# A change to a kernel

A Trainium2 kernel in raw Bass. Each change is traced through the code before it is run; then its result is given, and at the end why.

## The inputs

From the reference program:

~~~python
D_MODEL = 1024
BATCH = 1
SEQ = 256
DEPTH = 2
DEC_BATCH = 8
DEC_SEQ = 1
PAST_LEN = 1024
PAGE_SIZE = 128
CONV_W = D_MODEL // 4
CONV_K = 31
POOL_W = D_MODEL // 4
POOL_WINDOWS = (2, 4, 8, 16)
POOL_GROUPS = len(POOL_WINDOWS)
POOL_GW = POOL_W // POOL_GROUPS
POOL_BUF = max(POOL_WINDOWS) - 1
HEAD_DIM = 64
ATTN_W = D_MODEL - CONV_W - POOL_W
N_HEADS = ATTN_W // HEAD_DIM
N_KV_HEADS = 2
IDX_HEADS = 4
IDX_DIM = 64
INDEX_TOPK = 256
ROPE_THETA = 500000.0
ROPE_FRAC = 4
Q_BLOCK = 128
D_FF = 2816
D_MIX = CONV_W + POOL_W + ATTN_W
NORM_EPS = 1e-6
IN_SPLITS = (2 * CONV_W, POOL_W, ATTN_W, N_KV_HEADS * HEAD_DIM, N_KV_HEADS * HEAD_DIM,
             IDX_HEADS * IDX_DIM, IDX_DIM, IDX_HEADS)
D_IN = sum(IN_SPLITS)
kernel_name = 'hymba_conv_pool_dsa_decoder_step'
~~~

The reference program's inputs, by name, type and shape:

~~~text
x_prompt: float32 [1, 256, 1024]
x_sample: float32 [8, 1, 1024]
cache_k: float32 [2, 80, 128, 2, 64]
cache_v: float32 [2, 80, 128, 2, 64]
cache_kidx: float32 [2, 80, 128, 64]
state_conv: float32 [2, 8, 30, 256]
state_pool: float32 [2, 8, 15, 256]
page_table: int32 [8, 8]
ffn1_norm_pre: float32 [2, 1024]
ffn1_w_gate: float32 [2, 1024, 2816]
ffn1_w_up: float32 [2, 1024, 2816]
ffn1_w_down: float32 [2, 2816, 1024]
ffn1_norm_post: float32 [2, 1024]
mix_norm_pre: float32 [2, 1024]
w_in: float32 [2, 1024, 1860]
conv_dw: float32 [2, 31, 256]
conv_dw_bias: float32 [2, 256]
conv_ln_gain: float32 [2, 256]
conv_ln_bias: float32 [2, 256]
conv_pw: float32 [2, 256, 256]
pool_w: float32 [2, 4, 64, 64]
pool_scale: float32 [2, 256]
w_out: float32 [2, 1024, 1024]
mix_norm_post: float32 [2, 1024]
ffn2_norm_pre: float32 [2, 1024]
ffn2_w_gate: float32 [2, 1024, 2816]
ffn2_w_up: float32 [2, 1024, 2816]
ffn2_w_down: float32 [2, 2816, 1024]
ffn2_norm_post: float32 [2, 1024]
~~~

## The kernel

This version passes the check below. Parts that the changes do not touch are left out, as marked.

~~~python
from contextlib import ExitStack
import numpy as np
import concourse.bass as bass
from concourse import mybir
F32, F32R, I32 = mybir.dt.float32, mybir.dt.float32r, mybir.dt.int32
AL = mybir.AluOpType
ACT = mybir.ActivationFunctionType
AX = mybir.AxisListType
D, DFF, DEPTH = 1024, 2816, 2
NP, NB = 256, 8
NT = NP + NB
KD, KF = D // 128, DFF // 128
HD, NH, IH = 64, 8, 4
PAGE, NPG = 128, 8
PAST = PAGE * NPG
TOPK_P, TOPK_S = 64, 256
CK, PB = 31, 15
EPS = 1e-6
SCALE = HD ** -0.5
U_FFN = 3 * KF
N_IN, N_OUT = 16, 8
U_MIX = U_FFN
U_FFN2 = U_MIX + N_IN + N_OUT
UNITS = U_FFN2 + U_FFN
RAW, SPLIT, KV = 6, 3, 4
TAIL = 3
PRE1, POST1, PREM, POSTM, PRE2, POST2, PRE1N = (8 * i for i in range(7))
DW = 56
DWB, LNG, LNB, PSC = DW + 2 * CK, DW + 2 * CK + 2, DW + 2 * CK + 4, DW + 2 * CK + 6
NPAR = PSC + 2
C_ID, C_PERM, C_DUP, C_DUPP, C_SWAP, C_ONE = (128 * i for i in range(6))
C_COS = 768
C_SIN = C_COS + NT
C_CNT = C_SIN + NT
C_CA0 = C_CNT + 2 * NT
C_CA1 = C_CA0 + 128
C_WIM = C_CA1 + 256
C_WXM = C_WIM + 32
C_OWN = C_WXM + 128
NCONST = C_OWN + 128
SHIFTS = (27, 23, 19, 15, 11, 7, 3, 0)
NS = PAST + 1
BIG = 1e30
TAKEN = -2e38
SIGNALS = dict(
    w_hi=UNITS, w_lo=UNITS, unit_done=UNITS,
    gs=2 * KF, silu=2 * KF, us=2 * KF, mid=2 * KF, h_hi=2 * KF, h_lo=2 * KF,
    y_done=14, y_out=24, sq_post=24, mm_post=24, rms_post=3, y_new=24, h_new=24,
    x_hi=24, x_lo=24, sq_pre=24, mm_pre=24, rms_pre=3, rstd=3,
    chunk=15, perm=8, rope=8, wi_t=1, wi_mask=1, wi_x=1, wi_w=1, swap=1, lq=1,
    idx_p=4, idx_relu=4, v_t=1, v_nat=1, count=8, digit=8, conv_s=1, idx_d=1, idx_dr=1, idx_s=1, idx_x=1, pool_c=1,
    mask_p=1, mask_s=1, la=1,
    s_p=4, s_masked=4, p_exp=4, p_norm=4, p_t=8, p_tc=8, o_p=4, o_hi=4, o_lo=4,
    s_s=1, s_smax=1, p_sexp=1, p_snorm=1, p_st=1, p_stc=1, k_used=8, v_used=8, o_sc=1, o_st=1, o_ms=1,
    o_shi=1, o_slo=1, dg=1,
    tanh=2, glu=2, tap=CK, conv=CK, c_sum=1, c_cent=1, c_sq=1, c_var=1, c_rms=1, c_norm=1, c_silu=1,
    c_hi=1, c_lo=1, c_out=1, c_ohi=1, c_olo=1,
    pool_x=1, pool_y=1, pl_hi=1, pl_lo=1, pl_ohi=1, pl_olo=1,
    step=400, pstep=60, astep=40,
)
FIRST = dict(w_hi=3, w_lo=3, x_hi=8, x_lo=8, sq_pre=8, mm_pre=8, rms_pre=1, rstd=1,
             unit_done=1, gs=1, us=1, mid=1, h_lo=1)
def build(nc, xT, wts, par, cst, ptab, digits, kT, vC, kxT, scT, spT,
          yT, okT, ovT, okiT, ocP, ocS, opP, opS):
    ctx = ExitStack()
    with ctx:
        at = [nc.sbuf_base + 64 - nc.sbuf_base % 64]
        def place(name, shape, dt, where=at):
            n = 4 * int(np.prod(shape[1:]))
            t = nc.alloc_sbuf_tensor_at(name, shape, dt, offset=where[0])
            where[0] += -(-n // 32) * 32
            assert where[0] <= nc.sbuf_usable_end, (name, where[0])
            return t
        raw = place("raw", [128, RAW, 1024], F32)
        w_hi = place("w_hi", [128, SPLIT, 1024], F32R)
        w_lo = place("w_lo", [128, SPLIT, 1024], F32R)
        h = place("h", [128, KD, NT], F32)
        x_hi = place("x_hi", [128, KD, NT], F32R)
        y_at, vx_at = [at[0]], [at[0] - 4 * KD * NT]
        x_lo = place("x_lo", [128, KD, NT], F32R)
# ... lines 81 to 90 left out
        sq = place("sq", [128, KD, NT], F32)
# ... lines 92 to 96 left out
        rstd = place("rstd", [128, NT], F32)
        junk = place("junk", [128, 8], F32)
        pars = place("pars", [128, NPAR], F32)
# ... lines 100 to 106 left out
        LA = place("LA", [128, NB, 64], F32)
        LQ = place("LQ", [128, 4, 32], F32)
# ... lines 109 to 118 left out
        X = place("X", [128, NS], F32, s1)
# ... lines 120 to 131 left out
        Z = place("Z", [128, NS], F32)
# ... lines 133 to 167 left out
        PS = ctx.enter_context(nc.psum_tensor("PS", [128, 8, 512], F32))
        sem = {n: ctx.enter_context(nc.semaphore(n)) for n in SIGNALS}
        raw_full = [ctx.enter_context(nc.semaphore(f"raw_full{i}")) for i in range(RAW)]
        kv_full = [ctx.enter_context(nc.semaphore(f"kv_full{i}")) for i in range(KV)]
        result = ctx.enter_context(nc.semaphore("result"))
        vx_full = ctx.enter_context(nc.semaphore("vx_full"))
        vx_late = ctx.enter_context(nc.semaphore("vx_late"))
        setup, inputs, tables, pars_full, kx_full, state_full, stored = (
            ctx.enter_context(nc.semaphore(n))
# ... lines 177 to 179 left out
        ones = con[:, C_ONE:C_ONE + 128]
        def at_layer(L, name, k):
            return L * SIGNALS[name] + (k + FIRST.get(name, 0))
        ffn_loop = (KF - 1) // 3
        @block.sync
        def _(sp):
            def unit(n, i=0):
                if not isinstance(i, int) or n >= RAW:
                    sp.wait_ge(sem["w_hi"], i * RAW + (n - RAW + 1))
                    sp.wait_ge(sem["w_lo"], i * RAW + (n - RAW + 1))
                src = wts[n] if isinstance(i, int) else \
                    wts[bass.ds(i * RAW + n, 1)].rearrange("a p n -> p (a n)")
                sp.dma_start(raw[:, n % RAW, :], src).then_inc(raw_full[n % RAW], 16)
            def page(n):
                return sp.value_load(tab[0:1, n:n + 1] if isinstance(n, int) else tab[0:1, bass.ds(n, 1)], min_val=0, max_val=kT.shape[1] - 1)
            def cache(src, L, b, g, at):
                sp.dma_start(kv[:, b % KV, bass.ds(g * PAGE, PAGE)] if not isinstance(g, int) else
                             kv[:, b % KV, g * PAGE:g * PAGE + PAGE],
                             src[L, bass.ds(at, 1)].rearrange("b p n -> (b p) n")) \
                    .then_inc(kv_full[b % KV], 16)
            def batch(src, L, b, places, name, k):
                sp.wait_ge(sem[name], at_layer(L, name, k))
                for g in range(NPG):
                    cache(src, L, b, g, places[g])
            def first_values(L, b, places):
                for g in range(NPG):
                    sp.dma_start(vx[:, b, g * PAGE:g * PAGE + PAGE],
                                 vC[L, bass.ds(places[b][g], 1)].rearrange("b p n -> (b p) n")).then_inc(vx_full, 16)
            sp.dma_start(pars[:, :], par[0]).then_inc(inputs, 16)
            sp.dma_start(h[:, :, :], xT).then_inc(inputs, 16)
            sp.dma_start(con[:, C_ONE:C_COS], cst[:, C_ONE:C_COS]).then_inc(inputs, 16)
            for n in range(4):
                unit(n)
            sp.dma_start(con[:, 0:C_ONE], cst[:, 0:C_ONE]).then_inc(tables, 16)
            sp.dma_start(con[:, C_COS:], cst[:, C_COS:]).then_inc(tables, 16)
            sp.dma_start(tab[:, :], ptab).then_inc(tables, 16)
            sp.dma_start(radi[:, 0:len(SHIFTS)], digits).then_inc(tables, 16)
            for n in range(4, RAW):
                unit(n)
            sp.wait_ge(tables, 64)
            for L in range(DEPTH):
                n = L * UNITS + RAW
# ... lines 222 to 240 left out
                places = {b: [page(g + b * NPG) for g in range(NPG)] for b in (*range(KV, NB), 0, 1)}
                sp.wait_ge(sem["unit_done"], at_layer(L, "unit_done", U_MIX + N_IN - 1))
                first_values(L, 0, places)
                for b in range(KV, NB):
# ... lines 245 to 251 left out
                last = (L + 1) * UNITS + (RAW if L + 1 < DEPTH else TAIL)
                with sp.Fori(0, (last - n) // RAW) as i:
                    for j in range(RAW):
                        unit(n + j, i)
                for n in range(last - (last - n) % RAW, last):
                    unit(n)
            for d in range(KD):
                sp.wait_ge(sem["h_new"], at_layer(DEPTH - 1, "h_new", SIGNALS["h_new"] - KD + d + 1))
                sp.dma_start(yT[:, d, :], h[:, d, :]).then_inc(result, 16)
            sp.wait_ge(result, KD * 16)
        def raw_ready(e, L, u, i=0):
            e.wait_ge(raw_full[u % RAW], L * (16 * UNITS // RAW) + i * 16 + 16 * (u // RAW + 1))
        def split_free(e, L, u, i=0):
            e.wait_ge(sem["unit_done"], at_layer(L, "unit_done", i * RAW + (u - SPLIT + 1)))
        @block.scalar
        def _(act):
            def split(L, u, i=0, first=False):
                raw_ready(act, L, u, i)
                if not first:
                    split_free(act, L, u, i)
                act.activation(w_hi[:, u % SPLIT, :], raw[:, u % RAW, :], ACT.Copy).then_inc(sem["w_hi"], 1)
            def warm(i, func):
                act.activation(junk[:, i:i + 1], epsb[:, 0:1], func)
            def pre(L, k0, gain, u):
                for d in range(KD):
                    act.wait_ge(sem["h_new"], at_layer(L, "h_new", k0 + d + 1))
                    act.activation(x_hi[:, d, :], h[:, d, :], ACT.Copy,
                                   scale=pars[:, gain + d:gain + d + 1]).then_inc(sem["x_hi"], 1)
                    act.activation(sq[:, d, :], h[:, d, :], ACT.Square).then_inc(sem["sq_pre"], 1)
                split(L, u)
                act.wait_ge(sem["mm_pre"], at_layer(L, "mm_pre", k0 + KD))
                act.activation(rstd[:, :], PS[:, 7, 0:NT], ACT.Sqrt,
                               scale=1.0 / D, bias=epsb[:, 0:1]).then_inc(sem["rms_pre"], 1)
            def post(L, n, nxt):
                for d in range(KD):
                    if n == 1:
                        act.wait_ge(sem["unit_done"], at_layer(L, "unit_done", U_MIX + N_IN + d + 1))
                    elif d < KD - 1:
                        act.wait_ge(sem["y_done"], at_layer(L, "y_done", 7 * (n // 2) + d + 1))
                    else:
                        act.wait_ge(sem["unit_done"], at_layer(L, "unit_done", U_FFN if n == 0 else UNITS))
                    act.activation(y[:, d, :], PS[:, d, 0:NT], ACT.Copy).then_inc(sem["y_out"], 1)
                split(L, (U_FFN, U_FFN2, UNITS)[n] + 1)
                act.wait_ge(sem["mm_post"], at_layer(L, "mm_post", 8 * n + 8))
                four, at = (1, 0) if n == 1 else (4, 1)
                act.activation(rstd_post[:, :], PS[:, 0, 0:NT], ACT.Sqrt,
                               scale=four / D, bias=epsb[:, at:at + 1]).then_inc(sem["rms_post"], 1)
                pre(L, 8 * n, nxt, (U_FFN, U_FFN2, UNITS)[n] + 2)
                warm(1 + n, ACT.Tanh if n == 0 else ACT.Silu)
            def ffn(L, u0, f0):
                def silu(f, i=0):
                    act.wait_ge(sem["gs"], at_layer(L, "gs", i * 3 + (f0 + f + 1)))
                    act.activation(gs[:, f % 3, :], gs[:, f % 3, :], ACT.Silu).then_inc(sem["silu"], 1)
                def hi(f, k, i=0):
                    act.wait_ge(sem["mid"], at_layer(L, "mid", i * 3 + (f0 + f + 1)))
                    out = h_hi[:, k, :] if isinstance(k, int) else h_hi[:, bass.ds(k, 1), :]
                    act.activation(out, us[:, f % 3, :], ACT.Copy).then_inc(sem["h_hi"], 1)
                silu(0)
                split(L, u0 + 3)
                with act.Fori(0, ffn_loop) as i:
                    for f in range(1, 4):
                        split(L, u0 + 2 * f + 2, i)
                        silu(f, i)
                        split(L, u0 + 2 * f + 3, i)
                        hi(f - 1, i * 3 + (f - 1), i)
                split(L, u0 + 46)
                hi(KF - 1, KF - 1)
                split(L, u0 + 47)
                with act.Fori(0, 3) as i:
                    for k in range(48, 54):
                        split(L, u0 + k, i)
                warm(4 + f0 // KF, ACT.Sqrt)
                split(L, u0 + 66)
            def mixer(L):
                u0 = U_MIX
                taken = [0]
                def taps(n):
                    for k in range(taken[0], taken[0] + n):
                        if k == 0:
                            act.wait_ge(sem["glu"], at_layer(L, "glu", 2))
                        if k >= 2:
                            act.wait_ge(sem["conv"], at_layer(L, "conv", k - 1))
                        for c in range(2):
                            w = DW + CK * c + k
                            ins = act.activation((cv, cg)[k % 2][:, c, 0:NP], gp[:, c, k:k + NP], ACT.Copy,
                                                 scale=pars[:, w:w + 1])
                        ins.then_inc(sem["tap"], 1)
                    taken[0] += n
                def tanh(c):
                    act.wait_ge(sem["chunk"], at_layer(L, "chunk", 5 + 2 * c))
                    act.activation(cg[:, c, :], cg[:, c, :], ACT.Tanh, scale=0.5).then_inc(sem["tanh"], 1)
# ... lines 343 to 359 left out
                act.activation(X[:, 0:PAST], PS[:, 4:6, :].rearrange("p a b -> p (a b)"), ACT.Copy)
                act.activation(X[:, PAST:], PS[:, 6, 0:1], ACT.Copy).then_inc(sem["idx_x"], 1)
                for m in range(10, 12):
                    split(L, u0 + m)
# ... lines 364 to 375 left out
                def exps(j):
                    act.wait_ge(sem["s_masked"], at_layer(L, "s_masked", j + 1))
                    for a in range(2):
                        for b, (lo, hi) in enumerate(((0, 256), (256, 384))):
                            t = sp_[:, j % 2, a, lo:hi]
                            ins = act.activation(t, t, ACT.Exp, scale=SCALE,
                                                 bias=spm[:, j % 2, 2 * a + b:2 * a + b + 1],
                                                 accum_out=sps[:, j % 2, 2 * a + b:2 * a + b + 1])
                    ins.then_inc(sem["p_exp"], 1)
                exps(0)
                for j in range(4):
# ... lines 387 to 390 left out
                    for a in range(2):
                        act.wait_ge(sem["p_t"], at_layer(L, "p_t", 2 * j + a + 1))
                        if j:
                            act.wait_ge(sem["o_p"], at_layer(L, "o_p", j))
                        act.activation(pT[:, a, :], PS[:, (7, 0)[a], 0:384], ACT.Copy).then_inc(sem["p_tc"], 1)
                    act.wait_ge(sem["o_p"], at_layer(L, "o_p", j + 1))
                    act.activation(h_hi[:, 4 + j, 0:NP], PS[:, 1, 0:NP], ACT.Copy).then_inc(sem["o_hi"], 1)
                act.wait_ge(sem["c_cent"], at_layer(L, "c_cent", 1))
                act.activation(csq[:, :, :], cacc[:, :, :], ACT.Square).then_inc(sem["c_sq"], 1)
                act.wait_ge(sem["s_smax"], at_layer(L, "s_smax", 1))
                act.activation(psm[:, :], psm[:, :], ACT.Exp, scale=SCALE,
# ... lines 402 to 405 left out
                act.activation(pTs[:, :, :], PS[:, 7, :].rearrange(
                    "p (a b) -> p a b", a=NPG), ACT.Copy).then_inc(sem["p_stc"], 1)
                act.wait_ge(sem["c_norm"], at_layer(L, "c_norm", 1))
                for c in range(2):
# ... lines 410 to 412 left out
                act.wait_ge(sem["c_silu"], at_layer(L, "c_silu", 1))
                act.activation(cp_hi[:, :, :], cacc[:, :, :], ACT.Copy).then_inc(sem["c_hi"], 1)
                act.wait_ge(sem["pool_y"], at_layer(L, "pool_y", 1))
                act.activation(pl_hi[:, :, :], pw[:, :, :], ACT.Copy).then_inc(sem["pl_hi"], 1)
                act.wait_ge(sem["c_out"], at_layer(L, "c_out", 1))
                act.activation(h_hi[:, 0:2, :], PS[:, 4:6, 0:NT], ACT.Copy).then_inc(sem["c_ohi"], 1)
                act.wait_ge(sem["unit_done"], at_layer(L, "unit_done", u0 + N_IN))
                for c in range(2):
# ... lines 421 to 428 left out
                act.wait_ge(sem["o_ms"], at_layer(L, "o_ms", 1))
                act.activation(h_hi[:, 4:8, NP:], ms[:, :, :], ACT.Copy).then_inc(sem["o_shi"], 1)
                warm(0, ACT.Sqrt)
                for m in range(19, 25):
                    split(L, u0 + m)
            act.wait_ge(inputs, 48)
            act.wait_ge(setup, 1)
            for u in range(TAIL):
                act.wait_ge(raw_full[u], 16)
                act.activation(w_hi[:, u, :], raw[:, u, :], ACT.Copy).then_inc(sem["w_hi"], 1)
            for d in range(KD):
                act.activation(x_hi[:, d, :], h[:, d, :], ACT.Copy,
                               scale=pars[:, PRE1 + d:PRE1 + d + 1]).then_inc(sem["x_hi"], 1)
                act.activation(sq[:, d, :], h[:, d, :], ACT.Square).then_inc(sem["sq_pre"], 1)
            act.wait_ge(sem["mm_pre"], KD)
            act.activation(rstd[:, :], PS[:, 7, 0:NT], ACT.Sqrt, scale=1.0 / D,
                           bias=epsb[:, 0:1]).then_inc(sem["rms_pre"], 1)
            with act.Fori(0, DEPTH) as L:
                ffn(L, 0, 0)
# ... lines 448 to 453 left out
        def _(dve):
            tt, ts, stt = dve.tensor_tensor, dve.tensor_scalar, dve.scalar_tensor_tensor
            def split(L, u, i=0):
                raw_ready(dve, L, u, i)
                split_free(dve, L, u, i)
                dve.wait_ge(sem["w_hi"], L * UNITS + i * RAW + (u + 1))
                tt(w_lo[:, u % SPLIT, :], raw[:, u % RAW, :],
                    w_hi[:, u % SPLIT, :].bitcast(F32), AL.subtract).then_inc(sem["w_lo"], 1)
            def pre_lo(L, k, d, gain):
                dve.wait_ge(sem["x_hi"], at_layer(L, "x_hi", k + d + 1))
                stt(x_lo[:, d, :], h[:, d, :], pars[:, gain + d:gain + d + 1],
                    x_hi[:, d, :].bitcast(F32), AL.mult, AL.subtract).then_inc(sem["x_lo"], 1)
            steps = [0]
            def step(L, ins):
                steps[0] += 1
                ins.then_inc(sem["step"], 1)
                return steps[0]
            def after(L, k):
                dve.wait_ge(sem["step"], at_layer(L, "step", k))
            def post(L, n, gain, nxt):
                for d in range(KD):
                    dve.wait_ge(sem["y_out"], at_layer(L, "y_out", 8 * n + d + 1))
                    tt(sq[:, d, :], y[:, d, :], y[:, d, :], AL.mult).then_inc(sem["sq_post"], 1)
                split(L, (U_FFN, U_FFN2, UNITS)[n] + 1)
                dve.wait_ge(sem["rms_post"], at_layer(L, "rms_post", n + 1))
                after(L, step(L, dve.reciprocal(rstd_post[:, :], rstd_post[:, :])))
                for d in range(KD + 2):
                    if d < KD:
                        stt(y[:, d, :], y[:, d, :], pars[:, gain + d:gain + d + 1],
                            rstd_post[:, :], AL.mult, AL.mult).then_inc(sem["y_new"], 1)
                    if d > 1:
                        pre_lo(L, 8 * n, d - 2, nxt)
                split(L, (U_FFN, U_FFN2, UNITS)[n] + 2)
                dve.wait_ge(sem["rms_pre"], at_layer(L, "rms_pre", n + 1))
                dve.reciprocal(rstd[:, :], rstd[:, :]).then_inc(sem["rstd"], 1)
            def ffn(L, n, u0, f0):
                def gate(f, i=0):
                    dve.wait_ge(sem["unit_done"], at_layer(L, "unit_done", i * RAW + (u0 + 2 * f + 1)))
                    if not isinstance(i, int):
                        dve.wait_ge(sem["mid"], at_layer(L, "mid", i * 3 + (f0 + max(f - 2, 0))))
                    tt(gs[:, f % 3, :], PS[:, 2 * (f % 3), 0:NT], rstd[:, :], AL.mult).then_inc(sem["gs"], 1)
                def up(f, i=0):
                    dve.wait_ge(sem["unit_done"], at_layer(L, "unit_done", i * RAW + (u0 + 2 * f + 2)))
                    dve.wait_ge(sem["h_lo"], at_layer(L, "h_lo", i * 3 + (f0 + max(f - 2, 0))))
                    tt(us[:, f % 3, :], PS[:, 2 * (f % 3) + 1, 0:NT], rstd[:, :], AL.mult).then_inc(sem["us"], 1)
                def lo(f, k, i=0):
                    dve.wait_ge(sem["h_hi"], at_layer(L, "h_hi", i * 3 + (f0 + f + 1)))
                    if isinstance(k, int):
                        out, hi = h_lo[:, k, :], h_hi[:, k, :]
                    else:
                        out, hi = h_lo[:, bass.ds(k, 1), :], h_hi[:, bass.ds(k, 1), :]
                    tt(out, us[:, f % 3, :], hi.bitcast(F32), AL.subtract).then_inc(sem["h_lo"], 1)
                dve.wait_ge(sem["rstd"], at_layer(L, "rstd", n))
                gate(0)
                split(L, u0 + 3)
                up(0)
                with dve.Fori(0, ffn_loop) as i:
                    for f in range(1, 4):
                        split(L, u0 + 2 * f + 2, i)
                        gate(f, i)
                        split(L, u0 + 2 * f + 3, i)
                        lo(f - 1, i * 3 + (f - 1), i)
                        up(f, i)
                split(L, u0 + 46)
                lo(KF - 1, KF - 1)
                split(L, u0 + 47)
                with dve.Fori(0, 3) as i:
                    for k in range(48, 54):
                        split(L, u0 + k, i)
                split(L, u0 + 66)
            def mixer(L):
                u0 = U_MIX
                perms, ropes = [0], [0]
                def chunk(m, *outs):
                    dve.wait_ge(sem["unit_done"], at_layer(L, "unit_done", u0 + m + 1))
                    for n, (out, src, by) in enumerate(outs):
                        ins = stt(out, src, by[0], by[1], AL.mult, AL.mult)
                    ins.then_inc(sem["chunk"], 1)
                def plain(m, out):
                    chunk(m, (out, PS[:, 6 if m == 2 else m % 2, 0:NT], (1.0, rstd[:, :])))
                def rope(x, bank, own=None):
                    perms[0] += 1
                    dve.wait_ge(sem["perm"], at_layer(L, "perm", perms[0]))
                    tmp = rtmp[:, ropes[0] % 2, :]
                    if ropes[0] >= 2:
                        dve.wait_ge(sem["rope"], at_layer(L, "rope", ropes[0] - 1))
                    tt(tmp, PS[:, bank, 0:NT], con[:, C_SIN:C_SIN + NT], AL.mult)
                    b = step(L, tt(x, x if own is None else own, con[:, C_COS:C_COS + NT], AL.mult))
                    after(L, b)
                    ropes[0] += 1
                    tt(x, x, tmp, AL.add).then_inc(sem["rope"], 1)
                plain_cv = lambda m, c: chunk(m, (cv[:, c, :], PS[:, m % 2, 0:NT], (0.5, rstd[:, :])))
                def glu(c):
                    dve.wait_ge(sem["tanh"], at_layer(L, "tanh", c + 1))
                    if c == 0:
                        dve.wait_ge(state_full, L * 32 + 32)
                    stt(gp[:, c, CK - 1:], cg[:, c, 0:NP], 1.0, cv[:, c, 0:NP], AL.add, AL.mult)
                    stt(stc[:, c, :, CK - 1], cg[:, c, NP:], 1.0, cv[:, c, NP:], AL.add, AL.mult).then_inc(sem["glu"], 1)
                def add_heads(acc, r, c0, blk):
                    dve.wait_ge(sem["idx_relu"], at_layer(L, "idx_relu", 2 * blk + 2))
                    seen = con[:, c0:c0 + acc.shape[1]]
                    for hd in range(IH):
                        k = step(L, stt(acc[:, :], r[:, (hd % 2) * 2 + hd // 2, :],
                                        wi[:, 1 - blk, hd:hd + 1], seen, AL.mult, AL.add))
                        after(L, k)
                        seen = acc[:, :]
                def top8():
                    for work, top in ((wk1, best), (wk0, best0)):
                        dve.max(top[:, :], work[:, :])
                    dve.drain()
                    for work, top in ((wk1, best), (wk0, best0)):
                        dve.match_replace(work[:, :], top[:, :], work[:, :], TAKEN)
                    dve.drain()
# ... lines 567 to 569 left out
                def count_above_zero():
                    dve.wait_ge(sem["idx_x"], at_layer(L, "idx_x", 1))
                    dve.memset(prefix, 0)
                    return step(L, ts(Z[:, :], X[:, :], 0.0, 0.0, AL.is_ge, AL.add, accum_out=cnt))
                def signs(counted):
                    after(L, counted)
                    linked(ts(reach, cnt, float(TOPK_S), None, AL.is_ge))
                    ts(rank, reach, float(2 * TOPK_S - NS - 1), float(NS - TOPK_S + 1), AL.mult, AL.add)
                    linked(ts(sign, reach, 2.0, -1.0, AL.mult, AL.add))
                    linked(ts(Z[:, :], X[:, :], sign, None, AL.mult))
                def count(i):
                    if i == 0:
                        linked(tt(trial, prefix, radi[:, 0:1], AL.bitwise_or))
                    linked(ts(ties[:, :], Z[:, :], trial.bitcast(F32), 0.0, AL.is_ge, AL.add, accum_out=cnt))
                    tt(reach, cnt, rank, AL.is_ge).then_inc(sem["count"], 1)
                def digit(i):
                    dve.wait_ge(sem["digit"], at_layer(L, "digit", i + 1))
                    unit = 2.0 ** SHIFTS[i]
                    linked(ts(found, PS[:, 6, 448 + i:449 + i], unit if SHIFTS[i] else 0.5, -unit, AL.mult, AL.add))
                    if i < len(SHIFTS) - 1:
                        tt(trial, found, radi[:, i + 1:i + 2], AL.bitwise_or)
                    linked(tt(prefix, prefix, found, AL.bitwise_or))
                    if i < len(SHIFTS) - 1:
                        linked(tt(trial, trial, prefix, AL.bitwise_or))
                dve.wait_ge(tables, 64)
                dve.wait_ge(sem["rstd"], at_layer(L, "rstd", 1))
# ... lines 596 to 706 left out
                def masked(j):
                    dve.wait_ge(sem["s_p"], at_layer(L, "s_p", j + 1))
                    if j >= 2:
                        dve.wait_ge(sem["p_t"], at_layer(L, "p_t", 2 * j - 2))
                    s = sp_[:, j % 2, :, :]
                    linked(tt(s, PS[:, 2:4, 0:384], bias[:, :].unsqueeze(1).to_broadcast([128, 2, 384]), AL.add))
                    dve.tensor_reduce(spm[:, j % 2, 0:4:2], s[:, :, 0:256], AX.X, AL.max)
                    k = step(L, dve.tensor_reduce(spm[:, j % 2, 1:4:2], s[:, :, 256:384], AX.X, AL.max))
                    after(L, k)
                    ts(spm[:, j % 2, :], spm[:, j % 2, :], -SCALE, None, AL.mult).then_inc(sem["s_masked"], 1)
                def norm(j):
                    dve.wait_ge(sem["p_exp"], at_layer(L, "p_exp", j + 1))
                    after(L, step(L, dve.reciprocal(sps[:, j % 2, :], sps[:, j % 2, :])))
                    for b, (lo, hi) in enumerate(((0, 256), (256, 384))):
                        t = sp_[:, j % 2, :, lo:hi]
                        ins = tt(t, t, sps[:, j % 2, b:4:2].unsqueeze(2).to_broadcast([128, 2, hi - lo]), AL.mult)
                    ins.then_inc(sem["p_norm"], 1)
                def above():
                    digit(7)
                    linked(tt(thr, prefix.bitcast(F32), sign, AL.mult))
                    linked(ts(Z[:, :], X[:, :], thr, 0.0, AL.is_gt, AL.add, accum_out=cnt))
                    ts(room, cnt, -1.0, float(TOPK_S), AL.mult, AL.add)
                def equals():
                    linked(ts(equal[:, :], X[:, :], thr, None, AL.is_equal))
                    return step(L, dve.tensor_tensor_scan(ties[:, :], equal[:, :], equal[:, :], 0.0, AL.add, AL.bypass))
                def chosen(ranked):
                    after(L, ranked)
                    linked(stt(ties[:, :], ties[:, :], room, equal[:, :], AL.is_le, AL.mult))
                    return step(L, stt(Z[:, :], Z[:, :], -1.0, ties[:, :], AL.add, AL.add))
                def heads_out(j):
                    dve.wait_ge(sem["o_hi"], at_layer(L, "o_hi", j + 1))
                    tt(h_lo[:, 4 + j, 0:NP], PS[:, 1, 0:NP],
                        h_hi[:, 4 + j, 0:NP].bitcast(F32), AL.subtract).then_inc(sem["o_lo"], 1)
# ... lines 740 to 798 left out
                    split(L, u0 + m)
            for t, name in ((LA, "unit_done"), (LQ, "gs"), (gp, "us"), (pp, "mid"), (osb, "h_lo")):
                flat = t[:].rearrange("p a b -> p (a b)")
                dve.memset(flat, 0.0).then_inc(sem[name], 1)
            dve.memset(epsb[:, 0:1], EPS)
            dve.memset(epsb[:, 1:2], 4 * EPS).then_inc(setup, 1)
            dve.wait_ge(inputs, 48)
            for u in range(TAIL):
                dve.wait_ge(raw_full[u], 16)
                dve.wait_ge(sem["w_hi"], u + 1)
                tt(w_lo[:, u, :], raw[:, u, :], w_hi[:, u, :].bitcast(F32), AL.subtract).then_inc(sem["w_lo"], 1)
            for d in range(KD):
                dve.wait_ge(sem["x_hi"], d + 1)
                stt(x_lo[:, d, :], h[:, d, :], pars[:, PRE1 + d:PRE1 + d + 1],
                    x_hi[:, d, :].bitcast(F32), AL.mult, AL.subtract).then_inc(sem["x_lo"], 1)
            dve.wait_ge(sem["rms_pre"], 1)
            dve.reciprocal(rstd[:, :], rstd[:, :]).then_inc(sem["rstd"], 1)
            with dve.Fori(0, DEPTH) as L:
                ffn(L, 0, 0, 0)
# ... lines 818 to 822 left out
                dve.sem_inc(sem["step"], SIGNALS["step"] - steps[0])
        @block.tensor
        def _(pe):
            def three(out, w, cols, hi, lo, start, stop):
                pe.matmul(out, w_hi[:, w, cols], hi, start=start, stop=False)
                pe.matmul(out, w_hi[:, w, cols], lo, start=False, stop=False)
                return pe.matmul(out, w_lo[:, w, cols], hi, start=False, stop=stop)
            def split_ready(L, u, i=0):
                pe.wait_ge(sem["w_lo"], L * UNITS + i * RAW + (u + 1))
            def col(k):
                return slice(128 * k, 128 * k + 128)
            def rows_by_k(out, u, xh, xl, each=None):
                for k in range(KD):
                    if each is not None:
                        each(k)
                    ins = three(out, u % SPLIT, col(k), xh[:, k, :], xl[:, k, :], k == 0, k == KD - 1)
                return ins
            def post_sums(L, n):
                for d in range(KD):
                    pe.wait_ge(sem["sq_post"], at_layer(L, "sq_post", 8 * n + d + 1))
                    pe.matmul(PS[:, 0, 0:NT], ones, sq[:, d, :],
                              start=(d == 0), stop=(d == KD - 1)).then_inc(sem["mm_post"], 1)
            def pre_sum(L, n, d):
                pe.wait_ge(sem["sq_pre"], at_layer(L, "sq_pre", 8 * n + d + 1))
                pe.matmul(PS[:, 7, 0:NT], ones, sq[:, d, :],
                          start=(d == 0), stop=(d == KD - 1)).then_inc(sem["mm_pre"], 1)
            def first_units(L, n, u0):
                split_ready(L, u0 + 1)
                for d in range(KD):
                    pre_sum(L, n, d)
                    pe.wait_ge(sem["x_lo"], at_layer(L, "x_lo", 8 * n + d + 1))
                    for part in range(2):
                        ins = three(PS[:, part, 0:NT], (u0 + part) % SPLIT, col(d), x_hi[:, d, :], x_lo[:, d, :],
                                    d == 0, d == KD - 1)
                        if d == KD - 1:
                            ins.then_inc(sem["unit_done"], 1)
            def ffn(L, n, u0, f0):
                def gate_up(f, i=0):
                    for part in range(2):
                        u = u0 + 2 * f + part
                        split_ready(L, u, i)
                        pe.wait_ge(sem[("gs", "us")[part]], at_layer(L, ("gs", "us")[part], i * 3 + (f0 + max(f - 2, 0))))
                        ins = rows_by_k(PS[:, 2 * (f % 3) + part, 0:NT], u, x_hi, x_lo)
                        ins.then_inc(sem["unit_done"], 1)
                def down(k, at_k, i=0, order=range(KD), before={}, start=False, stop=False):
                    u = u0 + 2 * KF + k
                    split_ready(L, u, i)
                    pe.wait_ge(sem["h_lo"], at_layer(L, "h_lo", i * 6 + (f0 + k + 1)))
                    hi, lo = (t[:, at_k, :] if isinstance(at_k, int) else t[:, bass.ds(at_k, 1), :]
                              for t in (h_hi, h_lo))
                    for d in order:
                        if d in before:
                            pe.wait_ge(sem["us"], at_layer(L, "us", before[d]))
                        ins = three(PS[:, d, 0:NT], u % SPLIT, col(d), hi, lo, start, stop)
                        if stop and d < KD - 1:
                            ins.then_inc(sem["y_done"], 1)
                    ins.then_inc(sem["unit_done"], 1)
                first_units(L, n - 1, u0)
                with pe.Fori(0, ffn_loop) as i:
                    for f in range(1, 4):
                        gate_up(f, i)
                down(0, 0, order=(6, 7, 2, 3, 4, 5, 0, 1), start=True,
                     before={2: f0 + 20, 4: f0 + 21, 0: f0 + 22})
                with pe.Fori(0, 3) as i:
                    for k in range(1, 7):
                        down(k, i * 6 + k, i)
                for k in range(19, KF):
                    down(k, k, stop=(k == KF - 1))
            def mixer(L):
                u0 = U_MIX
                def unit(m, each=None):
                    split_ready(L, u0 + m)
                    if m > 2:
                        pe.wait_ge(sem["chunk"], at_layer(L, "chunk", m - 1))
                    rows_by_k(PS[:, 6 if m == 2 else m % 2, 0:NT], u0 + m, x_hi, x_lo, each).then_inc(sem["unit_done"], 1)
                def perm(m, x, bank, which=C_PERM):
                    pe.wait_ge(sem["chunk"], at_layer(L, "chunk", m + 1))
                    return pe.matmul(PS[:, bank, 0:NT], con[:, which:which + 128], x, start=True, stop=True)
                def digit(i):
                    pe.wait_ge(sem["count"], at_layer(L, "count", i + 1))
                    pe.matmul(PS[:, 6, 448 + i:449 + i], con[:, C_OWN:C_OWN + 128], rad[:, 1:2],
                              start=True, stop=True).then_inc(sem["digit"], 1)
                first_units(L, 0, u0)
                pe.wait_ge(tables, 64)
# ... lines 907 to 917 left out
                pe.wait_ge(sem["wi_mask"], at_layer(L, "wi_mask", 1))
                pe.matmul(PS[0:32, 2, 0:128], w4[:, :], con[:, C_ONE:C_ONE + 128], start=True, stop=True).then_inc(sem["wi_x"], 1)
                pe.wait_ge(sem["rope"], at_layer(L, "rope", 2))
                for c in range(2):
# ... lines 922 to 976 left out
                def keys(b):
                    if b == 0:
                        pe.wait_ge(sem["la"], at_layer(L, "la", 1))
                        pe.wait_ge(sem["idx_x"], at_layer(L, "idx_x", 1))
                    pe.wait_ge(kv_full[b % KV], L * 384 + 128 * (b // KV + 1))
                    for c in range(2):
                        ins = pe.matmul(PS[0:64, 4 + c, :], LA[:, b, :], kv[:, b % KV, 512 * c:512 * c + 512],
                                        start=(b == 0), stop=(b == NB - 1))
                    ins.then_inc(sem["k_used"], 1)
                def scores(j):
                    if j == 0:
                        pe.wait_ge(sem["rope"], at_layer(L, "rope", 8))
                    else:
                        pe.wait_ge(sem["s_masked"], at_layer(L, "s_masked", j))
                    for a in range(2):
                        rows = slice(64 * a, 64 * a + 64)
                        pe.matmul(PS[:, 2 + a, 0:256], aq[rows, j, 128:256], ak[rows, 0:256], start=True, stop=True)
                        ins = pe.matmul(PS[:, 2 + a, 256:384], aq[rows, j, 0:128], ak[rows, 0:128],
                                        start=True, stop=True)
                    ins.then_inc(sem["s_p"], 1)
# ... lines 997 to 1076 left out
                def half_out(o, first):
                    split_ready(L, u0 + N_IN + o)
                    for k in (range(4) if first else range(4, KD)):
                        ins = three(PS[:, o, 0:NT], (u0 + N_IN + o) % SPLIT, col(k), h_hi[:, k, :], h_lo[:, k, :],
                                    k == 0, k == KD - 1)
                    return ins
# ... lines 1083 to 1100 left out
                ffn(L, 0, 0, 0)
                post_sums(L, 0)
                mixer(L)
                post_sums(L, 1)
                ffn(L, 2, U_FFN2, KF)
                post_sums(L, 2)
            for d in range(KD):
                pe.wait_ge(sem["sq_pre"], DEPTH * SIGNALS["sq_pre"] + d + 1)
                pe.matmul(PS[:, 7, 0:NT], ones, sq[:, d, :],
                          start=(d == 0), stop=(d == KD - 1)).then_inc(sem["mm_pre"], 1)
        @block.gpsimd
        def _(pool):
            psteps = [0]
            def pstep(L, ins):
                psteps[0] += 1
                ins.then_inc(sem["pstep"], 1)
                pool.wait_ge(sem["pstep"], at_layer(L, "pstep", psteps[0]))
            def ffn(L, f0):
                def mid(f, i=0):
                    pool.wait_ge(sem["silu"], at_layer(L, "silu", i * 3 + (f0 + f + 1)))
                    pool.wait_ge(sem["us"], at_layer(L, "us", i * 3 + (f0 + f + 1)))
                    pool.tensor_tensor(us[:, f % 3, :], gs[:, f % 3, :], us[:, f % 3, :], AL.mult).then_inc(sem["mid"], 1)
                mid(0)
                with pool.Fori(0, ffn_loop) as i:
                    for f in range(1, 4):
                        mid(f, i)
            def add(L, n):
                for d in range(KD):
                    pool.wait_ge(sem["y_new"], at_layer(L, "y_new", 8 * n + d + 1))
                    pool.tensor_tensor(h[:, d, :], h[:, d, :], y[:, d, :], AL.add).then_inc(sem["h_new"], 1)
            pool.wait_ge(setup, 1)
            with pool.Fori(0, DEPTH) as L:
                pool.dma_start(stc[:, :, :, 0:CK - 1], scT[bass.ds(L, 1)].rearrange("a p c b k -> p (a c) b k")) \
                    .then_inc(state_full, 16)
                pool.dma_start(stp[:, :, :, 0:PB], spT[bass.ds(L, 1)].rearrange("a p c b k -> p (a c) b k")) \
# ... lines 1136 to 1144 left out
                for k in range(CK):
# ... lines 1146 to 1148 left out
                    other = total if k else pars[:, DWB:DWB + 2].unsqueeze(2).to_broadcast([128, 2, NP])
                    pool.tensor_tensor(total, (cv, cg)[k % 2][:, :, 0:NP], other, AL.add).then_inc(sem["conv"], 1)
                pool.wait_ge(sem["rope"], at_layer(L, "rope", 4))
                pool.dma_start(out(okT), ak[:, :]).then_inc(stored, 16)
# ... lines 1153 to 1179 left out
                add(L, 2)
                pool.wait_ge(sem["x_lo"], at_layer(L, "x_lo", 24))
                pool.dma_start(pars[:, :], par[bass.ds(L + 1, 1)].rearrange("a p n -> (a p) n")).then_inc(pars_full, 16)
                pool.wait_ge(pars_full, L * 16 + 16)
                pool.sem_inc(sem["pstep"], SIGNALS["pstep"] - psteps[0])
def _units(w):
    k, n = w.shape[0] // 128, w.shape[1] // 128
    return w.reshape(k, 128, n, 128).transpose(2, 1, 0, 3).reshape(n, 128, k * 128)
# ... lines 1188 to 1221 left out
def _digits():
    row = np.arange(128, dtype=np.int32) // NB
    return np.stack([row << s if s else row >> 1 for s in SHIFTS], axis=1).astype(np.int32)
def kernel(**inputs):
# ... lines 1226 to 1258 left out
        nxt = min(layer + 1, DEPTH - 1)
# ... lines 1260 to 1279 left out
    args = [nc.dram_tensor("in_" + n, v.shape, mybir.dt.from_np(v.dtype), kind="ExternalInput").ap()
            for n, v in arrays.items()]
    args += [nc.dram_tensor("out_" + n, s, F32, kind="ExternalOutput").ap() for n, s in outs.items()]
# ... lines 1283 to 1297 left out
~~~

## The check

Each version is built for the chip and then run in the instruction-level simulator with its race detector on. The run must end, and the outputs must be finite and agree with the reference within bounds. A version can fail by a data race, a semaphore race, a deadlock, NaN or inf, wrong values, a read of memory that it has not written, or a refusal by the build. The simulator fills memory that was never written with NaN and refuses most reads of bytes that still belong to an earlier tile.

## Change 1, to the kernel above

~~~diff
--- before.py
+++ after.py
@@ -40,12 +40,13 @@
 NCONST = C_OWN + 128
 SHIFTS = (27, 23, 19, 15, 11, 7, 3, 0)
 NS = PAST + 1
+ORDER = (0, 1, 7, 2, 3, 4, 5, 6)
 BIG = 1e30
 TAKEN = -2e38
 SIGNALS = dict(
     w_hi=UNITS, w_lo=UNITS, unit_done=UNITS,
     gs=2 * KF, silu=2 * KF, us=2 * KF, mid=2 * KF, h_hi=2 * KF, h_lo=2 * KF,
-    y_done=14, y_out=24, sq_post=24, mm_post=24, rms_post=3, y_new=24, h_new=24,
+    y_done=14, y_out=3, sq_post=24, y_sum=3, mm_post=3, rms_post=3, y_new=24, h_new=24,
     x_hi=24, x_lo=24, sq_pre=24, mm_pre=24, rms_pre=3, rstd=3,
     chunk=15, perm=8, rope=8, wi_t=1, wi_mask=1, wi_x=1, wi_w=1, swap=1, lq=1,
     idx_p=4, idx_relu=4, v_t=1, v_nat=1, count=8, digit=8, conv_s=1, idx_d=1, idx_dr=1, idx_s=1, idx_x=1, pool_c=1,
@@ -58,7 +59,7 @@
     pool_x=1, pool_y=1, pl_hi=1, pl_lo=1, pl_ohi=1, pl_olo=1,
     step=400, pstep=60, astep=40,
 )
-FIRST = dict(w_hi=3, w_lo=3, x_hi=8, x_lo=8, sq_pre=8, mm_pre=8, rms_pre=1, rstd=1,
+FIRST = dict(y_new=8, w_hi=3, w_lo=3, x_hi=8, x_lo=8, sq_pre=8, mm_pre=8, rms_pre=1, rstd=1,
              unit_done=1, gs=1, us=1, mid=1, h_lo=1)
 def build(nc, xT, wts, par, cst, ptab, digits, kT, vC, kxT, scT, spT,
           yT, okT, ovT, okiT, ocP, ocS, opP, opS):
@@ -255,8 +256,8 @@
                         unit(n + j, i)
                 for n in range(last - (last - n) % RAW, last):
                     unit(n)
-            for d in range(KD):
-                sp.wait_ge(sem["h_new"], at_layer(DEPTH - 1, "h_new", SIGNALS["h_new"] - KD + d + 1))
+            for i, d in enumerate(ORDER):
+                sp.wait_ge(sem["h_new"], at_layer(DEPTH - 1, "h_new", SIGNALS["h_new"] - KD + i + 1))
                 sp.dma_start(yT[:, d, :], h[:, d, :]).then_inc(result, 16)
             sp.wait_ge(result, KD * 16)
         def raw_ready(e, L, u, i=0):
@@ -273,8 +274,8 @@
             def warm(i, func):
                 act.activation(junk[:, i:i + 1], epsb[:, 0:1], func)
             def pre(L, k0, gain, u):
-                for d in range(KD):
-                    act.wait_ge(sem["h_new"], at_layer(L, "h_new", k0 + d + 1))
+                for i, d in enumerate(ORDER):
+                    act.wait_ge(sem["h_new"], at_layer(L, "h_new", k0 + i + 1))
                     act.activation(x_hi[:, d, :], h[:, d, :], ACT.Copy,
                                    scale=pars[:, gain + d:gain + d + 1]).then_inc(sem["x_hi"], 1)
                     act.activation(sq[:, d, :], h[:, d, :], ACT.Square).then_inc(sem["sq_pre"], 1)
@@ -290,9 +291,11 @@
                         act.wait_ge(sem["y_done"], at_layer(L, "y_done", 7 * (n // 2) + d + 1))
                     else:
                         act.wait_ge(sem["unit_done"], at_layer(L, "unit_done", U_FFN if n == 0 else UNITS))
-                    act.activation(y[:, d, :], PS[:, d, 0:NT], ACT.Copy).then_inc(sem["y_out"], 1)
+                    if d == 0:
+                        act.activation(y[:, 0, :], PS[:, 0, 0:NT], ACT.Copy).then_inc(sem["y_out"], 1)
+                    act.activation(sq[:, d, :], PS[:, d, 0:NT], ACT.Square).then_inc(sem["sq_post"], 1)
                 split(L, (U_FFN, U_FFN2, UNITS)[n] + 1)
-                act.wait_ge(sem["mm_post"], at_layer(L, "mm_post", 8 * n + 8))
+                act.wait_ge(sem["mm_post"], at_layer(L, "mm_post", n + 1))
                 four, at = (1, 0) if n == 1 else (4, 1)
                 act.activation(rstd_post[:, :], PS[:, 0, 0:NT], ACT.Sqrt,
                                scale=four / D, bias=epsb[:, at:at + 1]).then_inc(sem["rms_post"], 1)
@@ -436,7 +439,7 @@
             for u in range(TAIL):
                 act.wait_ge(raw_full[u], 16)
                 act.activation(w_hi[:, u, :], raw[:, u, :], ACT.Copy).then_inc(sem["w_hi"], 1)
-            for d in range(KD):
+            for d in ORDER:
                 act.activation(x_hi[:, d, :], h[:, d, :], ACT.Copy,
                                scale=pars[:, PRE1 + d:PRE1 + d + 1]).then_inc(sem["x_hi"], 1)
                 act.activation(sq[:, d, :], h[:, d, :], ACT.Square).then_inc(sem["sq_pre"], 1)
@@ -459,8 +462,9 @@
                 dve.wait_ge(sem["w_hi"], L * UNITS + i * RAW + (u + 1))
                 tt(w_lo[:, u % SPLIT, :], raw[:, u % RAW, :],
                     w_hi[:, u % SPLIT, :].bitcast(F32), AL.subtract).then_inc(sem["w_lo"], 1)
-            def pre_lo(L, k, d, gain):
-                dve.wait_ge(sem["x_hi"], at_layer(L, "x_hi", k + d + 1))
+            def pre_lo(L, k, i, gain):
+                d = ORDER[i]
+                dve.wait_ge(sem["x_hi"], at_layer(L, "x_hi", k + i + 1))
                 stt(x_lo[:, d, :], h[:, d, :], pars[:, gain + d:gain + d + 1],
                     x_hi[:, d, :].bitcast(F32), AL.mult, AL.subtract).then_inc(sem["x_lo"], 1)
             steps = [0]
@@ -471,18 +475,23 @@
             def after(L, k):
                 dve.wait_ge(sem["step"], at_layer(L, "step", k))
             def post(L, n, gain, nxt):
-                for d in range(KD):
-                    dve.wait_ge(sem["y_out"], at_layer(L, "y_out", 8 * n + d + 1))
-                    tt(sq[:, d, :], y[:, d, :], y[:, d, :], AL.mult).then_inc(sem["sq_post"], 1)
+                total = y[:, KD - 1, :]
+                for d in range(1, KD):
+                    dve.wait_ge(sem["sq_post"], at_layer(L, "sq_post", 8 * n + d + 1))
+                    ins = tt(total, sq[:, 0, :] if d == 1 else total, sq[:, d, :], AL.add)
+                    if d < KD - 1:
+                        after(L, step(L, ins))
+                ins.then_inc(sem["y_sum"], 1)
                 split(L, (U_FFN, U_FFN2, UNITS)[n] + 1)
                 dve.wait_ge(sem["rms_post"], at_layer(L, "rms_post", n + 1))
                 after(L, step(L, dve.reciprocal(rstd_post[:, :], rstd_post[:, :])))
-                for d in range(KD + 2):
-                    if d < KD:
-                        stt(y[:, d, :], y[:, d, :], pars[:, gain + d:gain + d + 1],
+                for i in range(KD + 2):
+                    if i < KD:
+                        d = ORDER[i]
+                        stt(y[:, d, :], PS[:, d, 0:NT] if d else y[:, d, :], pars[:, gain + d:gain + d + 1],
                             rstd_post[:, :], AL.mult, AL.mult).then_inc(sem["y_new"], 1)
-                    if d > 1:
-                        pre_lo(L, 8 * n, d - 2, nxt)
+                    if i > 1:
+                        pre_lo(L, 8 * n, i - 2, nxt)
                 split(L, (U_FFN, U_FFN2, UNITS)[n] + 2)
                 dve.wait_ge(sem["rms_pre"], at_layer(L, "rms_pre", n + 1))
                 dve.reciprocal(rstd[:, :], rstd[:, :]).then_inc(sem["rstd"], 1)
@@ -802,13 +811,14 @@
                 dve.memset(flat, 0.0).then_inc(sem[name], 1)
             dve.memset(epsb[:, 0:1], EPS)
             dve.memset(epsb[:, 1:2], 4 * EPS).then_inc(setup, 1)
+            dve.sem_inc(sem["y_new"], FIRST["y_new"])
             dve.wait_ge(inputs, 48)
             for u in range(TAIL):
                 dve.wait_ge(raw_full[u], 16)
                 dve.wait_ge(sem["w_hi"], u + 1)
                 tt(w_lo[:, u, :], raw[:, u, :], w_hi[:, u, :].bitcast(F32), AL.subtract).then_inc(sem["w_lo"], 1)
-            for d in range(KD):
-                dve.wait_ge(sem["x_hi"], d + 1)
+            for i, d in enumerate(ORDER):
+                dve.wait_ge(sem["x_hi"], i + 1)
                 stt(x_lo[:, d, :], h[:, d, :], pars[:, PRE1 + d:PRE1 + d + 1],
                     x_hi[:, d, :].bitcast(F32), AL.mult, AL.subtract).then_inc(sem["x_lo"], 1)
             dve.wait_ge(sem["rms_pre"], 1)
@@ -838,23 +848,24 @@
                     ins = three(out, u % SPLIT, col(k), xh[:, k, :], xl[:, k, :], k == 0, k == KD - 1)
                 return ins
             def post_sums(L, n):
-                for d in range(KD):
-                    pe.wait_ge(sem["sq_post"], at_layer(L, "sq_post", 8 * n + d + 1))
-                    pe.matmul(PS[:, 0, 0:NT], ones, sq[:, d, :],
-                              start=(d == 0), stop=(d == KD - 1)).then_inc(sem["mm_post"], 1)
-            def pre_sum(L, n, d):
-                pe.wait_ge(sem["sq_pre"], at_layer(L, "sq_pre", 8 * n + d + 1))
-                pe.matmul(PS[:, 7, 0:NT], ones, sq[:, d, :],
-                          start=(d == 0), stop=(d == KD - 1)).then_inc(sem["mm_pre"], 1)
+                pe.wait_ge(sem["y_out"], at_layer(L, "y_out", n + 1))
+                pe.wait_ge(sem["y_sum"], at_layer(L, "y_sum", n + 1))
+                pe.matmul(PS[:, 0, 0:NT], ones, y[:, KD - 1, :], start=True, stop=True).then_inc(sem["mm_post"], 1)
+            def pre_sum(L, n, i):
+                if i == 0:
+                    pe.wait_ge(sem["y_new"], at_layer(L, "y_new", 8 * n + 3))
+                pe.wait_ge(sem["sq_pre"], at_layer(L, "sq_pre", 8 * n + i + 1))
+                pe.matmul(PS[:, 7, 0:NT], ones, sq[:, ORDER[i], :],
+                          start=(i == 0), stop=(i == KD - 1)).then_inc(sem["mm_pre"], 1)
             def first_units(L, n, u0):
                 split_ready(L, u0 + 1)
-                for d in range(KD):
-                    pre_sum(L, n, d)
-                    pe.wait_ge(sem["x_lo"], at_layer(L, "x_lo", 8 * n + d + 1))
+                for i, d in enumerate(ORDER):
+                    pre_sum(L, n, i)
+                    pe.wait_ge(sem["x_lo"], at_layer(L, "x_lo", 8 * n + i + 1))
                     for part in range(2):
                         ins = three(PS[:, part, 0:NT], (u0 + part) % SPLIT, col(d), x_hi[:, d, :], x_lo[:, d, :],
-                                    d == 0, d == KD - 1)
-                        if d == KD - 1:
+                                    i == 0, i == KD - 1)
+                        if i == KD - 1:
                             ins.then_inc(sem["unit_done"], 1)
             def ffn(L, n, u0, f0):
                 def gate_up(f, i=0):
@@ -1104,10 +1115,12 @@
                 post_sums(L, 1)
                 ffn(L, 2, U_FFN2, KF)
                 post_sums(L, 2)
-            for d in range(KD):
-                pe.wait_ge(sem["sq_pre"], DEPTH * SIGNALS["sq_pre"] + d + 1)
+            for i, d in enumerate(ORDER):
+                if i == 0:
+                    pe.wait_ge(sem["y_new"], at_layer(DEPTH, "y_new", 3 - KD))
+                pe.wait_ge(sem["sq_pre"], DEPTH * SIGNALS["sq_pre"] + i + 1)
                 pe.matmul(PS[:, 7, 0:NT], ones, sq[:, d, :],
-                          start=(d == 0), stop=(d == KD - 1)).then_inc(sem["mm_pre"], 1)
+                          start=(i == 0), stop=(i == KD - 1)).then_inc(sem["mm_pre"], 1)
         @block.gpsimd
         def _(pool):
             psteps = [0]
@@ -1125,8 +1138,8 @@
                     for f in range(1, 4):
                         mid(f, i)
             def add(L, n):
-                for d in range(KD):
-                    pool.wait_ge(sem["y_new"], at_layer(L, "y_new", 8 * n + d + 1))
+                for i, d in enumerate(ORDER):
+                    pool.wait_ge(sem["y_new"], at_layer(L, "y_new", 8 * n + i + 1))
                     pool.tensor_tensor(h[:, d, :], h[:, d, :], y[:, d, :], AL.add).then_inc(sem["h_new"], 1)
             pool.wait_ge(setup, 1)
             with pool.Fori(0, DEPTH) as L:
~~~

### Trace

1. Hunks in order.
   - `ORDER = (0, 1, 7, 2, 3, 4, 5, 6)` is new. `y_out` and `mm_post` drop from 24 to 3 per layer, and `y_sum=3` is new.
   - `FIRST` gains `y_new=8`.
   - sync stores `h` blocks in `ORDER`.
   - ACT `pre` runs in `ORDER`. ACT `post` copies only bank 0 to `y[:, 0]` and squares every bank into `sq`, signalling `sq_post`. Its `mm_post` wait becomes n+1, and the prologue follows `ORDER`.
   - DVE `pre_lo` uses `ORDER`. DVE `post` adds the eight `sq` blocks into `y[:, 7]`, then scales straight from banks 1 to 7. `sem_inc(y_new, 8)` is added and the prologue is reordered.
   - PE `post_sums` is one matmul from `y[:, 7]` to bank 0. `pre_sum` adds a `y_new` wait, and `first_units` and the tail are reordered.
   - Pool `add` runs in `ORDER`.

2. Counts of the changed semaphores. ACT gives `sq_post` once per d, 8 per post and 24 per layer, against `sq_post=24`. `y_out` increments only at d == 0: 3 per layer. `y_sum` increments once per call, on the d = 7 add: 3. `mm_post` increments once per `post_sums`: 3. The waits `at_layer(L, "y_out", n + 1)`, `y_sum` n+1 and `mm_post` n+1 give 1, 2, 3 at L=0 and 4, 5, 6 at L=1. These match.

3. `y_new` with its offset. `dve.sem_inc(sem["y_new"], 8)` makes it 8 before the loop. Post 0 takes it to 9..16, post 1 to 17..24, post 2 to 25..32, and layer 1 to 33..56. Pool's first wait is 8*0+0+1+8 = 9, and its last is 24+16+8+8 = 56. PE `first_units(L, n - 1, u0)` with n=0 waits L*24 - 8 + 3 + 8: 3 at L=0, met by the sem_inc, and 27 at L=1, the third increment of layer 0's post 2. The mixer waits 11 and the second ffn 19. The tail `at_layer(DEPTH, "y_new", 3 - KD)` is 48-5+8 = 51, the third of 49..56. Only DVE increments it in the printed lines, so every count names one event.

4. Can PE overwrite bank 0 before ACT has both read it? ACT copies bank 0 (`y_out`) and squares it (`sq_post`). `post_sums` waits on `y_out` directly and on `y_sum`, whose adds waited for `sq_post` 8n+2 through 8n+8. Both reads are complete by then.

5. The DVE sum. At d=1 it waits `sq_post` 8n+2, which covers sq blocks 0 and 1, since ACT is strict FIFO. It writes `total = sq0 + sq1`. For d=2..7 the operand `total` was written by the previous add, so a same-engine read-after-write is in question. The Trainium skill (VectorE page) says the DRAIN that follows every DVE op does not make such a read safe, so a wait or an explicit drain is needed. `after(L, step(L, ins))` runs for d=1..6, so each next add waits. The seventh carries `y_sum`, on which PE waits. Closed.
   Steps grow by 6 per post, 18 in all, against the 400 padded by `SIGNALS["step"] - steps[0]`. The mixer's own count is partly left out.

6. Is `y[:, 7]` free at d=1, earlier than the old write? `y_at` is set to `x_lo`'s address just before `x_lo` is placed, so `y` probably lies on `x_lo`; its placing is left out. At posts 0 and 2 the write follows `sq_post` 2, hence `y_done` 2, which comes in the last `down`. Every `gate_up` read of `x_lo` precedes it on PE, whose matmuls complete in program order. At post 1 it follows `unit_done` of output unit 1, after the mixer's input units. Aliases inside the mixer are left out. The printed `vx` start (`x_hi`'s address) covers this region too. Old `y[:, 0]` was already written after output unit 0, at a comparable point, and the value matmuls feed `h_hi` ahead of that unit.

7. Can DVE overwrite `y[:, 7]` while PE still reads the sum? At i=2, `stt(y[:, 7, :], PS[:, 7, 0:NT] ...)` follows `rms_post` n+1. ACT signals that after waiting `mm_post` n+1, which PE's matmul fires on completion. Ordered.
   `y[:, 0]`, copied by ACT and read by DVE at i=0, is ordered by `y_out` to PE, `mm_post`, `rms_post`.

8. If `x_lo` shares `y`'s bytes, does the new order still protect them? `pre_lo` writes `x_lo[:, ORDER[i]]` after `x_hi` i+1, which follows `h_new` i+1, which Pool signals after reading `y[:, ORDER[i]]`. All three use the same `ORDER`, so equal indices meet. Example i=2: Pool adds block 7 as its third, ACT makes x_hi block 7 as its third, then DVE writes x_lo block 7. Safe.

9. PSUM is now held longer, because DVE reads banks 1..7 during scaling.
   - PE's first write is bank 7 in `pre_sum(L, n, 0)`, after the third `y_new`: blocks 0, 1, 7 are read. That also frees bank 1 for `first_units`.
   - Bank 0's last reader is ACT's Sqrt, ordered by `rms_post` before the first `y_new`.
   - Banks 2..6 are read at i=3..7 while PE writes only 0, 1 and 7, so the banks are disjoint.
   - `gate_up` f=1 writes banks 2 and 3, and the mixer's m=2 writes bank 6, only after `first_units` has waited the eighth `x_lo`. That chains through `x_hi` 8, `h_new` 8 and `y_new` 8. Closed.
   - The second `rows` of ACT reads, bank 7 into `rstd`, wait `mm_pre` k0+8.

10. `sq` changes writer from DVE to ACT. ACT's earlier `mm_pre` wait covers PE's reads of the previous pre squares. ACT rewrites `sq` in `pre` after `mm_post`, which follows `y_sum`, so DVE's reads are over. Other tensors on `sq`'s bytes are left out; the write at post 1 comes after output unit d has consumed all of `h_hi` and `h_lo`.

11. Accumulation. `post_sums` is `start=True, stop=True` in bank 0. `first_units` starts at i == 0 and stops at i == KD - 1 on banks 0 and 1, and `pre_sum` does the same on bank 7. Each group has its own bank, and ORDER is a permutation of 0..7, so every block is summed once. Ones times the free-dimension-aligned sum equals the former eight-matmul sum.

12. Legality. The `stt` has one PSUM tensor input plus SBUF `rstd_post` and a pointer scalar, which the Trainium skill (PSUM page) permits for VectorE. ACT may read PSUM. The matmul takes `y` from SBUF; its dtype is left out, though its plain DVE arithmetic without `bitcast` is consistent with F32.

13. A cycle? PE at `post_sums` waits for DVE's sum, which needs only ACT squares of completed banks. DVE's `split` U+1 needs `unit_done` from units already finished. The third `y_new` is issued before `pre_lo(0)`, so PE's new wait depends on nothing from PE beyond `mm_post`. No cycle.

14. Final stores. sync waits 24+16+i+1 = 41..48 and stores `ORDER[i]`, matching Pool's i-th add.

15. Weighing. No fault follows from the printed lines. The riskiest new access is DVE's late read of banks 1 and 7 against PE's next writes; it is closed by `pe.wait_ge(sem["y_new"], at_layer(L, "y_new", 8 * n + 3))`. Left over are the unprinted aliases of `y` and `sq`. The forecast is a pass.

Verdict before the run: it passes the check (chance of passing: 84 in 100).

### Result

The version passed the check. It also gave the right result on a Trainium2 chip.

## Why change 1 passed

A near version failed with a data race:

~~~text
PsumBankConflict: PSUM bank conflict (core 0): PE WRITE(PS) and the earlier DVE READ(PS) both use PSUM bank 7, partitions 0-31, and nothing orders them: the earlier instruction is DVE instruction #161 and engine PE is only synchronized with DVE instructions through #159.
[cut]
~~~

From that version to this one:

~~~diff
--- before.py
+++ after.py
@@ -60,5 +60,5 @@
     step=400, pstep=60, astep=40,
 )
-FIRST = dict(w_hi=3, w_lo=3, x_hi=8, x_lo=8, sq_pre=8, mm_pre=8, rms_pre=1, rstd=1,
+FIRST = dict(y_new=8, w_hi=3, w_lo=3, x_hi=8, x_lo=8, sq_pre=8, mm_pre=8, rms_pre=1, rstd=1,
              unit_done=1, gs=1, us=1, mid=1, h_lo=1)
 def build(nc, xT, wts, par, cst, ptab, digits, kT, vC, kxT, scT, spT,
@@ -812,4 +812,5 @@
             dve.memset(epsb[:, 0:1], EPS)
             dve.memset(epsb[:, 1:2], 4 * EPS).then_inc(setup, 1)
+            dve.sem_inc(sem["y_new"], FIRST["y_new"])
             dve.wait_ge(inputs, 48)
             for u in range(TAIL):
@@ -852,4 +853,6 @@
                 pe.matmul(PS[:, 0, 0:NT], ones, y[:, KD - 1, :], start=True, stop=True).then_inc(sem["mm_post"], 1)
             def pre_sum(L, n, i):
+                if i == 0:
+                    pe.wait_ge(sem["y_new"], at_layer(L, "y_new", 8 * n + 3))
                 pe.wait_ge(sem["sq_pre"], at_layer(L, "sq_pre", 8 * n + i + 1))
                 pe.matmul(PS[:, 7, 0:NT], ones, sq[:, ORDER[i], :],
@@ -1114,4 +1117,6 @@
                 post_sums(L, 2)
             for i, d in enumerate(ORDER):
+                if i == 0:
+                    pe.wait_ge(sem["y_new"], at_layer(DEPTH, "y_new", 3 - KD))
                 pe.wait_ge(sem["sq_pre"], DEPTH * SIGNALS["sq_pre"] + i + 1)
                 pe.matmul(PS[:, 7, 0:NT], ones, sq[:, d, :],
~~~

The change lets DVE scale straight from PSUM: `stt(y[:, d, :], PS[:, d, 0:NT] if d else y[:, d, :], ...)`. PE's next write to those banks is `pre_sum` at i == 0, into bank 7, while DVE reads bank 7 only at i == 2 of `ORDER`.

The near version had only the `sq_pre` wait. That reaches back through ACT and `h_new` 8n+1 to the first `y_new`, so only the bank 0 block is known done. The message fits: PE is synchronized through DVE #159, and the bank 7 reader is #161, likely the first and third scaling `stt`.

`pe.wait_ge(sem["y_new"], at_layer(L, "y_new", 8 * n + 3))` waits for that third one. The tail needs the same wait, 48-5+8 = 51. `FIRST["y_new"]` and `dve.sem_inc` keep the first trip valid: n = -1, L = 0 waits for 3, and L = 1 waits for 27, the third increment of layer 0's post 2 (25..32).

Before the change, ACT copied bank 7 to `y`; `y_out`, then `sq_post`, ordered that read before PE. Banks 2 to 6 are written only after the eighth `x_lo`, which follows all DVE reads.

The rule, one engine per bank and quadrant at a time, is in the message and in the Trainium skill's PSUM page, which reports a hardware error for it.

The trace in hindsight. The forecast was right. Step 9 decided it: "PE's first write is bank 7 in `pre_sum(L, n, 0)`, after the third `y_new`", supported by step 3's counts 3, 27 and 51. Recounted, these hold, as do 41..48 for the stores and 18 added steps per layer. 

Steps 6, 10 and 12 rested on left-out lines: the placing of `y`, other tensors on the bytes of `sq`, and the dtype of `y`. The pass settles these for the simulated run, and the correct chip result supports them. Step 10's reason for post 1 was thin: output unit d being done says nothing of units d+1 to 7, which still read `h_hi` and `h_lo`.

To carry over. When a PSUM read moves to another engine and later in time, take each bank's next writer and find which increment of the reader its wait chain reaches; in a reordered loop, check that this increment covers the first bank to be overwritten.
